# Gate/up phase of the FFN: main loop rewritten as a list of product steps with weight conversion two steps ahead, all engines in manual order

A Trainium2 kernel in Tile, reviewed for correctness before it was run.

## The reference

~~~python
import jax, jax.numpy as jnp
from jax import lax
import numpy as np
D_MODEL = 1024
BATCH = 1
SEQ = 1024
DEPTH = 1
MLA_HEADS = 8
Q_LORA_RANK = 256
KV_LORA_RANK = 128
QK_NOPE_DIM = 64
QK_ROPE_DIM = 32
V_HEAD_DIM = 64
MLA_SCALE = (QK_NOPE_DIM + QK_ROPE_DIM) ** -0.5
Q_BLOCK = 128
RET_HEADS = 8
RET_HEAD_DIM = 64
RET_CHUNK = 128
D_MIX = MLA_HEADS * V_HEAD_DIM + RET_HEADS * RET_HEAD_DIM
D_FF = 2816
ROPE_THETA = 10000.0
EPS = 1e-6
IN_SIZES = (Q_LORA_RANK, KV_LORA_RANK, QK_ROPE_DIM,
            RET_HEADS * RET_HEAD_DIM, RET_HEADS * RET_HEAD_DIM,
            RET_HEADS * RET_HEAD_DIM, RET_HEADS * RET_HEAD_DIM)
D_IN = sum(IN_SIZES)
SPLIT_POINTS = tuple(int(s) for s in np.cumsum(IN_SIZES)[:-1])
kernel_name = "hybrid_mla_retention_macaron_encoder"
def rms_norm(x, g):
    xf = x.astype(jnp.float32)
    y = xf * lax.rsqrt(jnp.mean(xf * xf, axis=-1, keepdims=True) + EPS)
    return (y * g.astype(jnp.float32)).astype(x.dtype)
def swiglu(x, w_gate, w_up, w_down):
    return (jax.nn.silu(x @ w_gate) * (x @ w_up)) @ w_down
def rope(x, pos_f):
    half = x.shape[-1] // 2
    inv = ROPE_THETA ** (-jnp.arange(half, dtype=jnp.float32) / half)
    ang = pos_f[..., None] * inv
    cos = jnp.cos(ang)[:, :, None, :]
    sin = jnp.sin(ang)[:, :, None, :]
    x1 = x[..., :half].astype(jnp.float32)
    x2 = x[..., half:].astype(jnp.float32)
    return jnp.concatenate([x1 * cos - x2 * sin, x1 * sin + x2 * cos], axis=-1).astype(x.dtype)
def mla_group(c_q, c_kv, k_pe_raw, pos_f, q_norm, w_uq, kv_norm, w_ukv):
    B, S, _ = c_q.shape
    H = MLA_HEADS
    q = (rms_norm(c_q, q_norm) @ w_uq).reshape(B, S, H, QK_NOPE_DIM + QK_ROPE_DIM)
    q_nope = q[..., :QK_NOPE_DIM]
    q_pe = rope(q[..., QK_NOPE_DIM:], pos_f)
    kv = (rms_norm(c_kv, kv_norm) @ w_ukv).reshape(B, S, H, QK_NOPE_DIM + V_HEAD_DIM)
    k_nope = kv[..., :QK_NOPE_DIM]
    v = kv[..., QK_NOPE_DIM:]
    k_pe = rope(k_pe_raw[:, :, None, :], pos_f)[:, :, 0]
    nb = S // Q_BLOCK
    def block(args):
        qn, qp = args
        s = (jnp.einsum('bqhd,bkhd->bhqk', qn, k_nope).astype(jnp.float32)
             + jnp.einsum('bqhr,bkr->bhqk', qp, k_pe).astype(jnp.float32))
        p = jax.nn.softmax(s * MLA_SCALE, axis=-1)
        return jnp.einsum('bhqk,bkhd->bqhd', p.astype(v.dtype), v)
    qn_b = q_nope.reshape(B, nb, Q_BLOCK, H, QK_NOPE_DIM).swapaxes(0, 1)
    qp_b = q_pe.reshape(B, nb, Q_BLOCK, H, QK_ROPE_DIM).swapaxes(0, 1)
    out = lax.map(block, (qn_b, qp_b))
    return out.swapaxes(0, 1).reshape(B, S, H * V_HEAD_DIM)
def retention_scan(q, k, v, log_gamma, inclusive):
    B, S, H, d = q.shape
    C = RET_CHUNK
    nc = S // C
    idx = jnp.arange(C, dtype=jnp.float32)
    rel = idx[:, None] - idx[None, :]
    mask = (rel >= 0) if inclusive else (rel > 0)
    d_inner = jnp.where(mask[None], jnp.exp(log_gamma[:, None, None] * jnp.maximum(rel, 0.0)[None]), 0.0)
    q_dec = jnp.exp(log_gamma[None, :] * (idx[:, None] + 1.0))
    k_dec = jnp.exp(log_gamma[None, :] * (C - 1.0 - idx)[:, None])
    c_dec = jnp.exp(log_gamma * C)
    def to_chunks(t):
        return t.reshape(B, nc, C, H, d).swapaxes(0, 1)
    def step(state, inp):
        qc, kc, vc = inp
        s = jnp.einsum('bihd,bjhd->bhij', qc, kc) * d_inner
        inner = jnp.einsum('bhij,bjhe->bihe', s, vc)
        cross = jnp.einsum('bihd,bhde->bihe', qc * q_dec[None, :, :, None], state)
        state = (state * c_dec[None, :, None, None]
                 + jnp.einsum('bjhd,bjhe->bhde', kc * k_dec[None, :, :, None], vc))
        return state, inner + cross
    state0 = jnp.zeros((B, H, d, d), jnp.float32)
    _, out = lax.scan(step, state0, (to_chunks(q), to_chunks(k), to_chunks(v)))
    return out.swapaxes(0, 1).reshape(B, S, H, d)
def retention_group(r_q, r_k, r_v, r_g, pos_f, decay_fwd, decay_bwd):
    B, S, _ = r_q.shape
    shp = (B, S, RET_HEADS, RET_HEAD_DIM)
    q = rope(r_q.reshape(shp), pos_f).astype(jnp.float32)
    k = rope(r_k.reshape(shp), pos_f).astype(jnp.float32) * (RET_HEAD_DIM ** -0.5)
    v = r_v.reshape(shp).astype(jnp.float32)
    lg_f = jax.nn.log_sigmoid(decay_fwd.astype(jnp.float32))
    lg_b = jax.nn.log_sigmoid(decay_bwd.astype(jnp.float32))
    fwd = retention_scan(q, k, v, lg_f, True)
    bwd = jnp.flip(retention_scan(jnp.flip(q, 1), jnp.flip(k, 1), jnp.flip(v, 1), lg_b, False), 1)
    o = fwd + bwd
    mu = jnp.mean(o, axis=-1, keepdims=True)
    var = jnp.mean(jnp.square(o - mu), axis=-1, keepdims=True)
    o = ((o - mu) * lax.rsqrt(var + EPS)).reshape(B, S, RET_HEADS * RET_HEAD_DIM)
    return (jax.nn.silu(r_g.astype(jnp.float32)) * o).astype(r_q.dtype)
def setup_inputs(seed: int = 0) -> dict:
    key = jax.random.key(seed)
    ks = jax.random.split(key, 24)
    f32 = jnp.float32
    def w(k, shape, fan_in):
        return jax.random.normal(k, shape, f32) * (fan_in ** -0.5)
    def gain(k, shape):
        return 1.0 + 0.02 * jax.random.normal(k, shape, f32)
    L = DEPTH
    offset = jax.random.randint(ks[1], (BATCH, 1), 0, 4096, dtype=jnp.int32)
    positions = offset + jnp.arange(SEQ, dtype=jnp.int32)[None, :]
    decay_init = jnp.asarray(np.log(2.0 ** (5.0 + np.arange(RET_HEADS)) - 1.0), f32)
    return {
        "x": jax.random.normal(ks[0], (BATCH, SEQ, D_MODEL), f32),
        "positions": positions,
        "ffn1_norm": gain(ks[2], (L, D_MODEL)),
        "ffn1_w_gate": w(ks[3], (L, D_MODEL, D_FF), D_MODEL),
        "ffn1_w_up": w(ks[4], (L, D_MODEL, D_FF), D_MODEL),
        "ffn1_w_down": w(ks[5], (L, D_FF, D_MODEL), D_FF),
        "mix_norm": gain(ks[6], (L, D_MODEL)),
        "w_in": w(ks[7], (L, D_MODEL, D_IN), D_MODEL),
        "q_norm": gain(ks[8], (L, Q_LORA_RANK)),
        "w_uq": w(ks[9], (L, Q_LORA_RANK, MLA_HEADS * (QK_NOPE_DIM + QK_ROPE_DIM)), Q_LORA_RANK),
        "kv_norm": gain(ks[10], (L, KV_LORA_RANK)),
        "w_ukv": w(ks[11], (L, KV_LORA_RANK, MLA_HEADS * (QK_NOPE_DIM + V_HEAD_DIM)), KV_LORA_RANK),
        "ret_decay_fwd": decay_init[None, :] + 0.05 * jax.random.normal(ks[12], (L, RET_HEADS), f32),
        "ret_decay_bwd": decay_init[None, :] + 0.05 * jax.random.normal(ks[13], (L, RET_HEADS), f32),
        "w_o": w(ks[14], (L, D_MIX, D_MODEL), D_MIX),
        "ffn2_norm": gain(ks[15], (L, D_MODEL)),
        "ffn2_w_gate": w(ks[16], (L, D_MODEL, D_FF), D_MODEL),
        "ffn2_w_up": w(ks[17], (L, D_MODEL, D_FF), D_MODEL),
        "ffn2_w_down": w(ks[18], (L, D_FF, D_MODEL), D_FF),
        "final_norm": gain(ks[19], (D_MODEL,)),
    }
def reference(x, positions, ffn1_norm, ffn1_w_gate, ffn1_w_up, ffn1_w_down, mix_norm, w_in,
              q_norm, w_uq, kv_norm, w_ukv, ret_decay_fwd, ret_decay_bwd, w_o,
              ffn2_norm, ffn2_w_gate, ffn2_w_up, ffn2_w_down, final_norm):
    pos_f = positions.astype(jnp.float32)
    h = x
    for l in range(DEPTH):
        h = h + 0.5 * swiglu(rms_norm(h, ffn1_norm[l]), ffn1_w_gate[l], ffn1_w_up[l], ffn1_w_down[l])
        n = rms_norm(h, mix_norm[l])
        proj = n @ w_in[l]
        c_q, c_kv, k_pe, r_q, r_k, r_v, r_g = jnp.split(proj, SPLIT_POINTS, axis=-1)
        a = mla_group(c_q, c_kv, k_pe, pos_f, q_norm[l], w_uq[l], kv_norm[l], w_ukv[l])
        r = retention_group(r_q, r_k, r_v, r_g, pos_f, ret_decay_fwd[l], ret_decay_bwd[l])
        h = h + jnp.concatenate([a, r], axis=-1) @ w_o[l]
        h = h + 0.5 * swiglu(rms_norm(h, ffn2_norm[l]), ffn2_w_gate[l], ffn2_w_up[l], ffn2_w_down[l])
    return rms_norm(h, final_norm)
_drawn_inputs = setup_inputs
def setup_inputs(seed=0):
    import zlib
    import numpy as np
    out = dict(_drawn_inputs(seed))
    spreads = {}
    factors = {'ffn1_norm': 5.535,
     'mix_norm': 3.334,
     'q_norm': 8.0,
     'kv_norm': 8.0,
     'ffn2_norm': 7.746,
     'final_norm': 2.835}
    for name, (base, spread) in spreads.items():
        noise = np.random.default_rng([zlib.crc32(name.encode()), seed]).standard_normal(out[name].shape)
        drawn = base * np.exp(spread * noise) if base else spread * noise
        out[name] = __import__('jax').numpy.asarray(drawn.astype(out[name].dtype))
    for name, factor in factors.items():
        out[name] = (out[name] * factor).astype(out[name].dtype)
    return out
~~~

## The kernel before

This version passed the check below.

Parts that the change does not touch are left out, as marked.

~~~python
import math
from contextlib import ExitStack
import numpy as np
import concourse.bass as bass
import concourse.tile as tile
from concourse import mybir
from concourse.bass_utils import run_bass_kernel_spmd
from concourse.masks import make_identity
from concourse._compat import with_exitstack
F32 = mybir.dt.float32
F32R = mybir.dt.float32r
BF16 = mybir.dt.bfloat16
I32 = mybir.dt.int32
AF = mybir.ActivationFunctionType
ALU = mybir.AluOpType
AX = mybir.AxisListType
PSUM = bass.MemoryType.PSUM
P = 128
S = 1024
NT = S // P
D = 1024
ND = D // P
DFF = 2816
NF = DFF // P
HA, HR, HD = 8, 8, 64
QL, KVL, RD = 256, 128, 32
QH = HD + RD
NC0 = QL + KVL + RD
C = 256
NCK = S // C
EPS = 1e-6
SCALE = QH ** -0.5
THETA = 10000.0
NROPE = 32
# ... lines 35 to 43 left out
def gap(pool, kb):
    pool.tile([P, kb * 256], F32, name="gap")
def fill_up(pool, size):
    pool.tile([P, size // 4], F32, name="fill", bufs=1)
class Layer:
    def __init__(self, ctx, tc):
        self.tc, self.nc, self.ctx, self.tctx = tc, tc.nc, ctx, ExitStack()
    def split(self, src, hi, lo, eng=None, scale=1.0):
        nc = self.nc
        eng = eng or nc.vector
        if scale == 1.0:
            nc.scalar.copy(out=hi, in_=src)
        else:
            nc.scalar.activation(out=hi, in_=src, func=AF.Copy, scale=scale)
        if scale == 1.0:
            eng.tensor_tensor(out=lo, in0=src, in1=hi.bitcast(F32), op=ALU.subtract)
        else:
            nc.vector.scalar_tensor_tensor(out=lo, in0=src, scalar=scale, in1=hi.bitcast(F32),
                                     op0=ALU.mult, op1=ALU.subtract)
    def rsqrt(self, pool, ss, mult, k, tag, later=False):
        v = self.nc.vector
        a = pool.tile([P, 4, k], F32, name=tag)
        x, y, t, w = (a[:, i] for i in range(4))
        ops = [
            lambda: v.tensor_scalar(out=x, in0=ss, scalar1=mult, scalar2=EPS,
                                    op0=ALU.mult, op1=ALU.add),
            lambda: v.tensor_scalar(out=t.bitcast(I32), in0=x.bitcast(I32), scalar1=1,
                                    scalar2=None, op0=ALU.logical_shift_right),
            lambda: v.tensor_scalar(out=y.bitcast(I32), in0=t.bitcast(I32), scalar1=-1.0,
                                    scalar2=float(0x5F3759DF), op0=ALU.mult, op1=ALU.add),
            lambda: v.tensor_scalar(out=w, in0=x, scalar1=-0.5, scalar2=None, op0=ALU.mult)]
        for _ in range(3):
            if k == 1:
                ops.append(lambda: v.scalar_tensor_tensor(out=t, in0=y, scalar=y, in1=w,
                                                          op0=ALU.mult, op1=ALU.mult))
            else:
                ops.append(lambda: v.tensor_tensor(out=t, in0=y, in1=y, op=ALU.mult))
                ops.append(lambda: v.tensor_tensor(out=t, in0=t, in1=w, op=ALU.mult))
            ops.append(lambda: v.scalar_tensor_tensor(out=y, in0=t, scalar=1.5, in1=y,
                                                      op0=ALU.add, op1=ALU.mult))
        if later:
# ... lines 85 to 93 left out
    def row_squares(self, pool, t, junk):
        nc = self.nc
        s2 = pool.tile([P, 2], F32, name="s2")
# ... lines 97 to 100 left out
        ss = pool.tile([P, 1], F32, name="ss")
        nc.vector.tensor_tensor(out=ss, in0=s2[:, 0:1], in1=s2[:, 1:2], op=ALU.add)
        return ss
    def norm_parts(self, gbc, alloc, x, early):
# ... lines 105 to 111 left out
        def stats(c, later=False):
            if early:
                junk = [self.ps.tile([P, S], F32, name="mm") for _ in range(2)]
            else:
                xns[c] = alloc()
                junk = [xns[c][:, i] for i in range(2)]
            ss = self.small.tile([P, 2], F32, name="ss2", bufs=4)
# ... lines 119 to 124 left out
        def scale(c, half):
# ... lines 126 to 130 left out
            for i in range(2):
                h, r = self.h[:, 2 * c + i, hs], rs[c][:, i:i + 1]
                if half:
                    nc.gpsimd.tensor_tensor(out=xn[:, i, hs], in0=h, in1=gbc[:, hs], op=ALU.mult)
                    v.tensor_scalar(out=xn[:, i, hs], in0=xn[:, i, hs], scalar1=r, scalar2=None,
                                    op0=ALU.mult)
                else:
                    v.scalar_tensor_tensor(out=xn[:, i, hs], in0=h, scalar=r, in1=gbc[:, hs],
                                           op0=ALU.mult, op1=ALU.mult)
                some(1)
        def turn(c, q):
            ps = self.ps.tile([P, 2, 2, P], F32, name="tp")
# ... lines 143 to 151 left out
    def gain_rows(self, pool, gain):
        gbc = pool.tile([P, D], F32, name="gbc", bufs=1)
        self.nc.sync.dma_start(out=gbc, in_=gain.partition_broadcast(P))
        return gbc
    def x_tiles(self, pool):
        return [pool.tile([P, 2, 2, S], F32R, name=f"x{i}") for i in range(ND // 2)]
# ... lines 158 to 161 left out
    def start(self, x):
        nc, tc = self.nc, self.tc
        keep = self.ctx.enter_context(tc.tile_pool(name="keep", bufs=1))
        fill_up(keep, 480)
        self.small = self.ctx.enter_context(tc.tile_pool(name="small", bufs=2))
        self.ps = self.ctx.enter_context(tc.tile_pool(name="ps", bufs=2, space=PSUM))
        fill_up(self.ctx.enter_context(tc.tile_pool(name="edge", bufs=1, side="right")), 480)
        self.h = self.ctx.enter_context(tc.tile_pool(name="h", bufs=1)).tile([P, NT, D], F32,
                                                                             name="h")
        self.xv = x[0].rearrange("(t p) d -> t p d", p=P)
        dram = self.ctx.enter_context(tc.tile_pool(name="dram", bufs=1,
                                                   space=bass.MemoryType.DRAM))
        self.hid = dram.tile([NF // 2, 7, P, 512], F32, name="hid")
        self.wdt = dram.tile([NF // 2, 4, P, 512], F32, name="wdt")
        self.hres = dram.tile([NT, P, D], F32, name="hres")
        self.load_x(0, 1)
        warm = self.small.tile([P, 1], F32, name="warm", bufs=1)
        nc.vector.memset(warm, 0.0)
        nc.scalar.activation(out=warm, in_=warm, func=AF.Silu)
        self.ident = keep.tile([P, P], F32, name="ident")
        make_identity(nc, self.ident)
    def load_x(self, a, b):
        for t in range(a, b):
            self.nc.sync.dma_start(out=self.h[:, t, :], in_=self.xv[t])
    def ffn(self, gain, wg, wu, wd, first, extra=None):
        nc, tc = self.nc, self.tc
        with ExitStack() as ctx:
            self.gate_up(ctx, gain, wg, wu, wd, first)
        if first:
            self.tabs = self.tctx.enter_context(tc.tile_pool(name="tabs", bufs=1))
            fill_up(self.tabs, 32)
        with ExitStack() as ctx:
            self.down(ctx, wd, first, extra)
    def gate_up(self, ctx, gain, wg, wu, wd, first):
        nc, tc, v = self.nc, self.tc, self.nc.vector
        HF = S // 2
        def open_pool(name, bufs=1, side="left"):
            return ctx.enter_context(tc.tile_pool(name=name, bufs=bufs, side=side,
                                                  reuse_waits="tile"))
        epool = open_pool("early")
        early = epool.tile([P, 4, 512], F32, name="early")
# ... lines 203 to 206 left out
        def fetch(n, f):
            raw = raws[n, f] = rpool.tile([P, D], F32, name="raw")
            w = {"g": wg, "u": wu}[n][0]
            nc.sync.dma_start(out=raw.rearrange("p (t n) -> p t n", n=P),
                              in_=w[:, f * P:(f + 1) * P].rearrange("(t p) n -> p t n", p=P))
        h1, h2 = slice(0, 512), slice(512, 1024)
        def combine(f):
            g, u = raws["g", f], raws["u", f]
            s = {k: spool.tile([P, 512], F32, name="s") for k in (1, 3, 2, 4)}
            tt = nc.gpsimd.tensor_tensor
            tt(out=s[1], in0=u[:, h1], in1=u[:, h2], op=ALU.add)
            tt(out=s[2], in0=s[1], in1=g[:, h1], op=ALU.subtract)
            tt(out=s[3], in0=g[:, h1], in1=u[:, h1], op=ALU.subtract)
            tt(out=s[4], in0=g[:, h2], in1=s[2], op=ALU.subtract)
            sums[f] = s
        def convert(f, k):
            src = (raws["g", f][:, h1] if k == "a11" else raws["g", f][:, h2] if k == "a12" else
                   raws["u", f][:, h2] if k == "a22" else sums[f][k])
            w = wpool.tile([P, 2, 512], F32R, name="gu")
            self.split(src, w[:, 0], w[:, 1])
            wts[f, k] = w
        def product(out, f, a, b, start):
            w, x = wts.pop((f, a)), X[b]
            for dt in range(4):
                l, r = w[:, :, dt * P:(dt + 1) * P], x[:, :, dt]
                for i, (p, q) in enumerate(((0, 0), (0, 1), (1, 0))):
                    nc.tensor.matmul(out, l[:, p], r[:, q], start=start and dt == 0 and i == 0,
                                     stop=dt == 3 and i == 2, skip_group_check=True)
        all_ = slice(0, D)
        room = {"u2": ((4, h1), (6, h1)), "u3": ((5, h1), (7, h1)), "up": ((0, all_), (1, all_)),
                "gate1": ((2, h1), (2, h2)), "gate2": ((3, h1), (3, h2)),
                "p1": ((4, h2), (5, h2)), "s": ((6, h2), (7, h2))}
        turns = {}
        def take(name):
# ... lines 241 to 244 left out
        def p1(f):
            banks[f] = [self.ps.tile([P, HF], F32, name="dn")]
            product(banks[f][0], f, "a11", "11", True)
            kept[f, "p1"] = (early[:, 2 * f] if f < 2 else
                             take("p1"))
            nc.scalar.copy(out=kept[f, "p1"], in_=banks[f][0])
        def p2(f):
            product(banks[f][0], f, "a12", "21", False)
            kept[f, "gate1"] = (early[:, 2 * f + 1] if f < 2 else
                                take("gate1"))
            nc.scalar.activation(out=kept[f, "gate1"], in_=banks[f][0], func=AF.Silu)
        def add(out, ps, other):
            v.tensor_tensor(out=out, in0=ps, in1=other, op=ALU.add)
        def p6(f):
            b = self.ps.tile([P, HF], F32, name="tp")
            product(b, f, 2, "t2", True)
            kept[f, "u2"] = take("u2")
            add(kept[f, "u2"], b, kept[f, "p1"])
        def p7(f):
            mm = self.ps.tile([P, S], F32, name="mm")
            banks[f] += [mm[:, h1], mm[:, h2]]
            product(banks[f][1], f, 3, "t3", True)
            kept[f, "u3"] = take("u3")
            add(kept[f, "u3"], banks[f][1], kept[f, "u2"])
        def p5(f):
            product(banks[f][2], f, 1, "t1", True)
            kept[f, "up"] = take("up")
            add(kept[f, "up"][:, h2], banks[f][2], kept[f, "u3"])
        def p4(f):
            product(banks[f][1], f, "a22", "t4", False)
            up = kept[f, "up"]
            add(up[:, h1], banks[f][1], kept[f, "u2"])
            v.tensor_tensor(out=up[:, h1], in0=up[:, h1], in1=kept[f, "gate1"], op=ALU.mult)
        def p3(f):
            product(banks[f][2], f, 4, "22", False)
            up, g = kept[f, "up"], take("gate2")
            add(g, banks[f][2], kept[f, "u2"])
            nc.scalar.activation(out=g, in_=g, func=AF.Silu)
            v.tensor_tensor(out=up[:, h2], in0=up[:, h2], in1=g, op=ALU.mult)
            kept[f, "hidden"] = up
        def store(f):
            up, m = kept[f, "hidden"], f // 2
            nc.sync.dma_start(out=self.hid[m, f % 2], in_=up[:, h1])
            if f % 2:
                nc.sync.dma_start(out=self.hid[m, 2], in_=up[:, h2])
        def hidden_sums(m):
            e, o = kept.pop((2 * m, "hidden")), kept.pop((2 * m + 1, "hidden"))
            s1, s2 = take("s"), take("s")
            tt = nc.gpsimd.tensor_tensor
            tt(out=s1, in0=e[:, h2], in1=o[:, h2], op=ALU.add)
            tt(out=s2, in0=s1, in1=e[:, h1], op=ALU.subtract)
            tt(out=e[:, h2], in0=e[:, h1], in1=e[:, h2], op=ALU.subtract)
            tt(out=e[:, h1], in0=o[:, h1], in1=s2, op=ALU.subtract)
            return [lambda i=i, s=s: nc.sync.dma_start(out=self.hid[m, i], in_=s)
                    for i, s in ((3, s1), (4, s2), (5, e[:, h2]), (6, e[:, h1]))]
        def fetch_down(m):
            b = kept["down"] = epool.tile([P, 4, 512], F32, name="early")
            for i in range(2):
                nc.sync.dma_start(out=b[:, 2 * i:2 * i + 2].rearrange("p k n -> p (k n)"),
                                  in_=wd[0][(2 * m + i) * P:(2 * m + i + 1) * P])
        def down_sums(m):
            b = kept.pop("down")
            tt = nc.gpsimd.tensor_tensor
            tt(out=b[:, 0], in0=b[:, 1], in1=b[:, 0], op=ALU.subtract)
            tt(out=b[:, 1], in0=b[:, 3], in1=b[:, 1], op=ALU.subtract)
            tt(out=b[:, 3], in0=b[:, 3], in1=b[:, 0], op=ALU.subtract)
            tt(out=b[:, 2], in0=b[:, 2], in1=b[:, 3], op=ALU.subtract)
            return [lambda i=i, j=j: nc.sync.dma_start(out=self.wdt[m, i], in_=b[:, j])
                    for i, j in ((0, 0), (1, 3), (2, 1), (3, 2))]
        pools = {}
        def x_block(k):
            pools[k] = tc.tile_pool(name=f"x{k}", bufs=1, reuse_waits="tile")
            pool = pools[k].__enter__()
            ctx.push(pools[k])
            X[k] = pool.tile([P, 2, 4, HF], F32R, name=f"x{k}")
        for k in ("11", "21", "t2", "t3", "t1", "t4"):
            x_block(k)
        with tc.tile_pool(name="gbc", bufs=2, reuse_waits="tile") as gpool:
            if first:
                self.load_x(1, 4)
            gbc = self.gain_rows(gpool, gain[0])
            fetch("g", 0)
            fetch("u", 0)
            if first:
                self.load_x(4, NT)
            else:
                for t in range(NT):
                    nc.sync.dma_start(out=self.hres[t], in_=self.h[:, t])
            fetch("g", 1)
            rs = {}
            def stats(t0, n):
                ss = gpool.tile([P, n], F32, name=f"ssn{n}", bufs=2)
                for i in range(n):
                    junk = self.ps.tile([P, S], F32, name="mm")
# ... lines 339 to 346 left out
            def turn(k, t, src):
                ps = self.ps.tile([P, 4, P], F32, name="tp")
# ... lines 349 to 351 left out
                self.split(ps, dst[:, 0], dst[:, 1])
            convert(0, "a11")
            convert(0, "a12")
            for c in range(2):
                stats(2 * c, 2)
# ... lines 357 to 359 left out
            for t in range(4):
                turn("21", t, self.h[:, t, h2])
            p1(0)
            combine(0)
            stats(4, 4)
            p2(0)
            convert(1, "a11")
            convert(1, "a12")
            tt = lambda eng, o, a, b: eng.tensor_tensor(out=o, in0=a, in1=b, op=ALU.subtract)
            t2s = {}
            for t in range(4):
                lo, hi = self.h[:, t], self.h[:, t + 4]
                scale(t + 4)
                t2s[t] = gpool.tile([P, 512], F32, name="t2", bufs=4)
                tt(v, lo[:, h1], hi[:, h1], lo[:, h1])
                tt(v, t2s[t], hi[:, h2], lo[:, h1])
                turn("t2", t, t2s[t])
                tt(nc.gpsimd, hi[:, h1], hi[:, h2], hi[:, h1])
                tt(nc.gpsimd, lo[:, h2], lo[:, h2], t2s[t])
            p1(1)
            for k in (2, 3):
                convert(0, k)
            for t in range(4):
                turn("t3", t, self.h[:, t + 4, h1])
            p2(1)
            p6(0)
            for t in range(4):
                turn("t1", t, self.h[:, t, h1])
            p7(0)
            for k in (1, "a22"):
                convert(0, k)
            fetch("u", 1)
            for t in range(4):
                turn("t4", t, self.h[:, t, h2])
            p5(0)
            convert(0, 4)
            combine(1)
        x_block("22")
        for t in range(4):
            turn("22", t, self.h[:, t + 4, h2])
        p4(0)
        p3(0)
        def block(f):
            stores = []
            if f + 1 < NF:
                fetch("g", f + 1)
            store(f - 1)
            if f % 2 == 0:
                stores += hidden_sums(f // 2 - 1)
            if f == 2:
                fetch_down(0)
            if f + 1 < NF:
                fetch("u", f + 1)
            if f > 1:
                convert(f, "a11")
            convert(f, 2)
            if f > 1:
                p1(f)
            convert(f, 3)
            p6(f)
            for g in stores:
                g()
            if f > 1:
                convert(f, "a12")
            stores = down_sums(f // 2 if f % 2 else 0) if f > 1 and (f % 2 or f == 2) else []
            p7(f)
            convert(f, 1)
            if f > 1:
                p2(f)
            convert(f, "a22")
            p5(f)
            for g in stores:
                g()
            if f % 2 == 0:
                fetch_down(f // 2)
            convert(f, 4)
            p4(f)
            if f + 1 < NF:
                combine(f + 1)
            p3(f)
        block(1)
        with tc.manual_schedule(engines={nc.gpsimd.engine, nc.sync.engine}):
            for f in range(2, NF):
                block(f)
            store(NF - 1)
            for g in hidden_sums(NF // 2 - 1):
                g()
    def down(self, ctx, wd, first, extra):
        nc, tc = self.nc, self.tc
        v = nc.vector
        tail = not first
        upool = ctx.enter_context(tc.tile_pool(name="u", bufs=1))
        rpool = ctx.enter_context(tc.tile_pool(name="rawd", bufs=3, reuse_waits="tile"))
        wpool = ctx.enter_context(tc.tile_pool(name="wd", bufs=NF // 2 + 1 if tail else 3,
                                               reuse_waits="tile"))
        res = self.xv if first else self.hres
        HF, NM = 512, NF // 2
        u1, u2, u3 = (upool.tile([P, 4, HF], F32, name=f"u{i}") for i in range(3))
        def quadrant(i, j, t):
            return self.h[:, 4 * i + t, j * HF:(j + 1) * HF]
        def operands(m, a, b):
            raw = rpool.tile([P, 2, HF], F32, name="rawd")
            nc.sync.dma_start(out=raw[:, 0], in_=self.hid[m, a])
            if isinstance(b, int):
                src = self.wdt[m, b - 1]
            else:
                r, c = 2 * m + b[0], b[1] * HF
                src = wd[0][r * P:(r + 1) * P, c:c + HF]
            nc.sync.dma_start(out=raw[:, 1], in_=src)
            w = wpool.tile([P, 2, 2, HF], F32R, name="wd")
            self.split(raw.rearrange("p k n -> p (k n)"), w[:, 0].rearrange("p k n -> p (k n)"),
                       w[:, 1].rearrange("p k n -> p (k n)"))
            return w
        def mm(out, w, t, start, stop):
            ts_ = slice(t * P, (t + 1) * P)
            for i, (p, q) in enumerate(((0, 0), (0, 1), (1, 0))):
                nc.tensor.matmul(out, w[:, p, 0, ts_], w[:, q, 1], start=start and i == 0,
                                 stop=stop and i == 2, skip_group_check=True)
        def half_add(out, ps, other):
            v.scalar_tensor_tensor(out=out, in0=ps, scalar=0.5, in1=other, op0=ALU.mult,
                                   op1=ALU.add)
        def add(i, j, t, u):
            q = quadrant(i, j, t)
            nc.gpsimd.tensor_tensor(out=q, in0=q, in1=u[:, t], op=ALU.add)
        def to_quadrant(i, j):
            return lambda t, ps: half_add(quadrant(i, j, t), ps, quadrant(i, j, t))
        def after1(t, ps):
            nc.scalar.activation(out=u1[:, t], in_=ps, func=AF.Copy, scale=0.5)
# ... lines 488 to 499 left out
        for n, (side, on, a, b, after) in enumerate(passes):
            if not on and side == 0:
                banks[0] = [self.ps.tile([P, HF], F32, name=("dn", "tp")[t % 2]) for t in range(4)]
            elif not on:
                ms = [self.ps.tile([P, S], F32, name="mm") for _ in range(2)]
                banks[1] = [ms[t // 2][:, t % 2 * HF:(t % 2 + 1) * HF] for t in range(4)]
            if tail and n == len(passes) - 1:
                ws = [operands(m, a, b) for m in range(NM)]
                for t in range(4):
# ... lines 509 to 512 left out
            for m in range(NM):
                w = operands(m, a, b)
                for t in range(4):
                    mm(banks[side][t], w, t, not on and m == 0, m == NM - 1)
                if n == 0 and m == 2:
                    for t in range(NT):
                        nc.sync.dma_start(out=self.h[:, t], in_=res[t])
                if n == 1 and m == 2 and extra:
                    with tc.tile_pool(name="tab", bufs=1) as pool:
                        extra(pool.tile([P, 2 * D], F32, name="tab"))
            for t in range(4):
                after(t, banks[side][t])
    def tables(self, buf, positions, dec_f, dec_b):
        nc, v = self.nc, self.nc.vector
        n, H2, at = NROPE, 2 * HR, 0
        def scratch(*shape):
# ... lines 529 to 531 left out
            at += size
            return t if len(shape) == 1 else t.rearrange("p (a b) -> p a b", a=shape[0])
        d, a, z, z2 = (scratch(H2) for _ in range(4))
        nc.sync.dma_start(out=d[:, 0:HR], in_=dec_f[0].partition_broadcast(P))
        nc.sync.dma_start(out=d[:, HR:H2], in_=dec_b[0].partition_broadcast(P))
        v.scalar_tensor_tensor(out=a, in0=d, scalar=-1.0, in1=d, op0=ALU.mult, op1=ALU.max)
        nc.scalar.activation(out=z, in_=a, func=AF.Exp, scale=-1.0)
# ... lines 539 to 547 left out
        lg = self.lg = self.tabs.tile([P, H2], F32, name="lg")
        v.scalar_tensor_tensor(out=lg, in0=a, scalar=-2.0, in1=d, op0=ALU.mult, op1=ALU.add)
        pairs = lg.rearrange("p (s g a) -> p s g a", s=2, a=2)
        self.cdec = self.tabs.tile([P, 2, HR // 2], F32, name="cdec")
# ... lines 552 to 556 left out
        lgr = self.lgr = self.tabs.tile([P, HR], F32, name="lgr")
        v.tensor_copy(out=lgr[f_], in_=lg[f_, 0:HR])
        v.tensor_copy(out=lgr[b_], in_=lg[b_, HR:H2])
        i_, dist = scratch(1), scratch(4)
        nc.gpsimd.iota(i_, pattern=[[0, 1]], base=0, channel_multiplier=1,
                       allow_small_or_imprecise_dtypes=True)
        tab = self.kdec = self.tabs.tile([P, 2, H2], F32, name="kdec")
# ... lines 564 to 576 left out
        at += 1
        nc.sync.dma_start(out=pi_.bitcast(I32), in_=positions[0].rearrange("(t p) -> p t", p=P))
        v.tensor_copy(out=pf, in_=pi_.bitcast(I32))
        for f in range(n):
            nc.gpsimd.memset(inv[:, f:f + 1], float(np.float32(THETA ** (-f / n))))
        nc.gpsimd.memset(hp, math.pi / 2)
        self.cos = self.tabs.tile([P, NT, n], F32, name="cos")
        self.sin = self.tabs.tile([P, NT, n], F32, name="sin")
# ... lines 585 to 602 left out
    def masks(self):
        nc, v, lg = self.nc, self.nc.vector, self.lg
        W = C + P
        dpos, dneg = self.rg[:, 1, 0:W], self.rg[:, 2, 0:W]
        nc.gpsimd.iota(dpos, pattern=[[1, W]], base=-P, channel_multiplier=-1,
                       allow_small_or_imprecise_dtypes=True)
        v.tensor_scalar(out=dneg, in0=dpos, scalar1=-1.0, scalar2=0.0, op0=ALU.mult, op1=ALU.max)
# ... lines 610 to 619 left out
    def rope(self, pool, src, dst, cos, sin, nh, half):
        nc, v = self.nc, self.nc.vector
        a = pool.tile([P, nh, 2, half], F32, name="ropeA")
        b = pool.tile([P, nh, 2, half], F32, name="ropeB")
        s4 = src.rearrange("p h (two f) -> p h two f", two=2)
        d4 = dst.rearrange("p h (two f) -> p h two f", two=2)
        for t, table in ((a, cos), (b, sin)):
            tb = table.unsqueeze(1).unsqueeze(1).broadcast_to([P, nh, 2, half])
            v.tensor_tensor(out=t, in0=s4, in1=tb, op=ALU.mult)
        nc.gpsimd.tensor_tensor(out=d4[:, :, 0], in0=a[:, :, 0], in1=b[:, :, 1], op=ALU.subtract)
        nc.gpsimd.tensor_tensor(out=d4[:, :, 1], in0=a[:, :, 1], in1=b[:, :, 0], op=ALU.add)
    def mix(self, mix_norm, w_in, q_norm, w_uq, kv_norm, w_ukv, w_o):
        nc, tc = self.nc, self.tc
        rctx, kctx, xctx, cctx, mctx = (ExitStack() for _ in range(5))
        def open_pool(name, bufs=1, side="right"):
            return tc.tile_pool(name=name, bufs=bufs, side=side)
        with open_pool("edge2") as edge, open_pool("rg") as rg_pool:
            fill_up(edge, 32)
            self.rg = rg_pool.tile([P, NT, HR * HD], F32, name="rg")
            c_pool = cctx.enter_context(open_pool("c", side="left"))
            self.c = c_pool.tile([P, NT, NC0], F32, name="c")
            ret = self.project(mix_norm, w_in, q_norm, kv_norm, rctx, kctx, xctx)
            with open_pool("ret", 2) as pool:
                with tc.manual_schedule():
                    mla = self.mla_prepare(ret.send(pool), w_uq, w_ukv)
                    next(mla)
# ... lines 646 to 651 left out
            with open_pool("qn") as qn_pool, open_pool("rawo", 4) as raws:
                self.qn = qn_pool.tile([P, NT, HA, QH], F32, name="qn")
                with open_pool("mla") as keep:
                    project_out = self.out_project(raws, keep, rg_pool, w_o)
                    with open_pool("vhl") as vpool:
                        try:
                            mla.send((keep, vpool))
# ... lines 659 to 662 left out
                        next(project_out)
                        with open_pool("atts", 2) as small, open_pool("att", 2) as pool:
                            self.attention(small, pool, project_out)
                    for _ in project_out:
                        pass
    def project(self, mix_norm, w_in, q_norm, kv_norm, rctx, kctx, xctx):
        nc, tc = self.nc, self.tc
        w = w_in[0].rearrange("(t p) n -> p t n", p=P)
        CW = 256
        wctx = ExitStack()
        xpool = xctx.enter_context(tc.tile_pool(name="x", bufs=1, side="right"))
        x = self.x_tiles(xpool)
        with (tc.tile_pool(name="gap", bufs=1) as pg, tc.tile_pool(name="w0", bufs=2) as p0,
              tc.tile_pool(name="xn", bufs=2, side="right") as pn):
            gap(pg, 23)
            w0 = p0.tile([P, 2, ND, NC0], F32R, name="w0", bufs=1)
            for dt in range(0, ND, 2):
                raw = p0.tile([P, 2, NC0], F32, name="raw0")
                nc.sync.dma_start(out=raw, in_=w[:, dt:dt + 2, 0:NC0])
                self.split(raw, w0[:, 0, dt:dt + 2], w0[:, 1, dt:dt + 2])
            gbc = self.gain_rows(p0, mix_norm[0])
            stats, scale, turn = self.norm_parts(
                gbc, lambda: pn.tile([P, 2, D], F32, name="xn"), x, False)
            order = (2, 3, 0, 1)
            def products(t):
                ts_ = slice(t * P, (t + 1) * P)
                o = self.ps.tile([P, 512], F32, name="dn")
# ... lines 690 to 694 left out
            stats(order[1])
            for i, c in enumerate(order):
                scale(c, 0)
                scale(c, 1)
                for q in range(4):
                    turn(c, q)
                if i + 2 < len(order):
                    stats(order[i + 2])
                products(2 * c)
                products(2 * c + 1)
        wpool = wctx.enter_context(tc.tile_pool(name="win", bufs=2, side="right"))
        tiles = {}
        def load(ch, dt):
            raw = wpool.tile([P, 2, CW], F32, name="rawin")
            c0 = NC0 + ch * CW
            nc.sync.dma_start(out=raw, in_=w[:, dt:dt + 2, c0:c0 + CW])
            wts = []
            for i in range(2):
                wts.append(wpool.tile([P, 2, CW], F32R, name="win", bufs=5))
# ... lines 714 to 716 left out
        for ch in range(8):
            if ch % 2 == 0:
                ms = [self.ps.tile([P, S], F32, name="mm") for _ in range(2)]
                os_ = [ms[t // 4][:, (t % 4) * CW:(t % 4 + 1) * CW] for t in range(NT)]
            else:
                ms = [self.ps.tile([P, 512], F32, name=("dn", "tp")[i % 2]) for i in range(4)]
                os_ = [ms[t // 2][:, (t % 2) * CW:(t % 2 + 1) * CW] for t in range(NT)]
            for dt in range(ND):
                if dt % 2 == 0:
                    wt = load(ch, dt)
                if ch == 7 and dt == 6:
                    ret = self.retention(xpool)
                    next(ret)
# ... lines 730 to 738 left out
            if ch == 0:
                self.rq, self.rk, self.mask, self.rv = (
                    ctx.enter_context(tc.tile_pool(name=nm, bufs=1)).tile([P, HR, k], F32, name=nm)
# ... lines 742 to 748 left out
            for t in range(NT):
# ... lines 750 to 754 left out
                elif kind == 2:
                    vv = self.rv[:, t, cs].rearrange("p (h d) -> p h d", h=nh)
                    nc.scalar.copy(out=self.rv[:, t, cs], in_=os_[t])
                    mu = self.small.tile([P, nh], F32, name="mu")
# ... lines 759 to 767 left out
    def retention(self, xpool):
# ... lines 769 to 772 left out
        def carve(name, dtype, *names):
            buf = xpool.tile([P, 4 * S], dtype, name=name, bufs=1)
# ... lines 775 to 788 left out
        def transposes(src, hp, half, ps=None):
            cs = slice(hp * P, (hp + 1) * P)
            if ps is None:
                ps = self.ps.tile([P, 512], F32, name="tp")
# ... lines 793 to 841 left out
        def states(hp, ps=None):
            if ps is None:
                ps = self.ps.tile([P, 512], F32, name="tp")
# ... lines 845 to 874 left out
        def scores(h, half, c):
            k, q = kTs[h // 2, half], qz[half][h % 2]
            if c == 0:
                ps = self.ps.tile([P, S], F32, name="mm")
# ... lines 879 to 885 left out
        def masked(h, half, c):
# ... lines 887 to 889 left out
            sf = take("sw", R2, C) if whole(h) else pool.tile([P, R2, C], F32, name="sf", bufs=2)
# ... lines 891 to 898 left out
        def cross(h, half):
            q = qz[half][h % 2]
            u = us[h, half] = self.ps.tile([P, 512], F32, name="dn")
# ... lines 902 to 930 left out
        def output(h, half):
            ot = units[h, half] = pool.tile([P, 512], F32, name="ot")
# ... lines 933 to 935 left out
        def back(h, half):
            ot = units.pop((h, half))
            ps = self.ps.tile([P, 512], F32, name="tp")
# ... lines 939 to 945 left out
        def square(hp, half):
            sq = sums[hp, half] = pool.tile([P, 4, P], F32, name="sq", bufs=1)
            queues["act"].append((("sq", hp, half), lambda: nc.scalar.activation(
                out=sq, in_=place(self.rq, hp, half), func=AF.Square)))
        def total(hp, half):
            need("act", ("sq", hp, half))
            if half == 0:
                sums[hp] = self.small.tile([P, 2, 4, 2], F32, name="ss16")
# ... lines 954 to 982 left out
        ps = self.ps.tile([P, S], F32, name="mm")
# ... lines 984 to 990 left out
        states(0, self.ps.tile([P, S], F32, name="mm")[:, 0:512])()
# ... lines 992 to 994 left out
        places["shl"].append(pool.tile([P, S], F32R, name="shl", bufs=1))
        places["qdec"].append(pool.tile([P, C], F32, name="qdec", bufs=1))
        qdist = pool.tile([P, C], F32, name="qdist", bufs=1)
# ... lines 998 to 1004 left out
        for i in range(-1, n + 7):
            now, past, old = unit(i), unit(i - 1), unit(i - 2)
            if i == n - 2:
                yield xpool.tile([P, 4 * S], F32, name="x0", bufs=1)
# ... lines 1009 to 1058 left out
    def low_rank_norms(self, pool, q_norm, kv_norm):
# ... lines 1060 to 1064 left out
        s2 = self.small.tile([P, 2, NT], F32, name="ss16")
        for t in range(NT):
            sq = pool.tile([P, QL], F32, name="ropeA")
# ... lines 1068 to 1081 left out
    def mla_prepare(self, raw, w_uq, w_ukv):
        nc, v, c = self.nc, self.nc.vector, self.c
        NQ = HA * QH
# ... lines 1085 to 1091 left out
        def transposes(col, tiles, rows=P):
            ps = self.ps.tile([P, 512], F32, name="tp")
# ... lines 1094 to 1098 left out
        def cq(u):
            ps = transposes(0, [(2 * u + i, j) for i in range(2) for j in range(2)])
            cqTs[u] = qpool.tile([P, 2, 2, 2, P], F32R, name="cqT")
            dst = cqTs[u].rearrange("p s i j n -> p s (i j n)")
            self.split(ps, dst[:, 0], dst[:, 1])
        wv = pool.tile([P, 2, HA * HD], F32R, name="wv", bufs=1)
        wq = qpool.tile([P, 2, 2, NQ], F32R, name="wq", bufs=1)
        again = pool.tile([P, S], F32, name="rawm", bufs=1)
# ... lines 1107 to 1114 left out
        self.ckvT = keep.tile([P, 2, S], F32R, name="ckvT")
        self.wk = keep.tile([P, 2, HA * HD], F32R, name="wk")
        self.kT = [keep.tile([P, 2, S], F32R, name=f"kT{i}") for i in range(2)]
        self.vhl = vpool.tile([P, NT, HA, 2, HD], F32R, name="vhl")
# ... lines 1119 to 1127 left out
        def queries(t):
            cqT = cqTs[t // 2]
            q_ps = self.ps.tile([P, S], F32, name="mm")[:, 32:32 + NQ]
# ... lines 1131 to 1139 left out
        def values(t):
            ts_ = slice(t * P, (t + 1) * P)
            v_ps = self.ps.tile([P, 512], F32, name="dn")
# ... lines 1143 to 1160 left out
    def attention(self, small, pool, after):
# ... lines 1162 to 1170 left out
        def keys(hp):
            tmp = pool.tile([P, S], F32, name="k2", bufs=1)
            second[hp] = tmp
            for half in range(2):
                hs = slice(half * 512, (half + 1) * 512)
                ps = self.ps.tile([P, 512], F32, name="dn")
# ... lines 1177 to 1182 left out
        def queries(h, halves=(0, 1)):
            if halves[0] == 0:
                qTs[h] = pool.tile([P, 2, S], F32R, name="qTa")
            qT = qTs[h]
            for half in halves:
                ps = self.ps.tile([P, 512], F32, name="tp")
# ... lines 1189 to 1194 left out
        def scores(h, t):
            kT, qT = self.kT[h % 2], qTs[h]
            ts_ = slice(t * P, (t + 1) * P)
            ps = self.ps.tile([P, S], F32, name="mm")
# ... lines 1199 to 1202 left out
            mx = small.tile([P, 1], F32, name="mx", bufs=4)
            v.tensor_reduce(out=mx, in_=ps, axis=AX.X, op=ALU.min)
            pr = pool.tile([P, S], F32, name="pr")
            if t % 2 == 0:
                sums[h, t // 2] = small.tile([P, 2], F32, name="sum", bufs=6)
# ... lines 1208 to 1210 left out
        def flip(h, t):
            pr = pts.pop((h, t))
            if t % 2 == 0:
                pts[h, "T", t // 2] = pool.tile([P, 2, NT, 2 * P], F32R, name="pT")
            pT = pts[h, "T", t // 2]
            for half in range(2):
                ps = self.ps.tile([P, 512], F32, name="tp")
# ... lines 1218 to 1224 left out
        def values(h, u):
            pT = pts.pop((h, "T", u))
            ps = self.ps.tile([P, 512], F32, name="dn")
# ... lines 1228 to 1233 left out
            ot = small.tile([P, 2 * P], F32, name="ota")
            nc.scalar.copy(out=ot, in_=o)
            pts[h, "O", u] = ot
        def finish(h, u):
            ot = pts.pop((h, "O", u))
            ps = self.ps.tile([P, 512], F32, name="dn")
            for j in range(2):
                nc.tensor.transpose(ps[:, j * P:(j + 1) * P], ot[:, j * P:(j + 1) * P], self.ident)
            on = small.tile([P, 2, HD], F32, name="ona")
            v.tensor_reduce(out=on, in_=ps[:, 0:2 * P].rearrange("p (j s e) -> p j e s", j=2, s=2),
                            axis=AX.X, op=ALU.add)
            ri = small.tile([P, 2], F32, name="ri", bufs=6)
# ... lines 1246 to 1271 left out
    def out_project(self, raws, keep, rg_pool, w_o):
        nc, tc, v = self.nc, self.tc, self.nc.vector
        w = w_o[0].rearrange("(t p) n -> p t n", p=P)
        CW = 256
        NCH = D // CW
        mixed = self.qn.rearrange("p t (g a) d -> p t g (a d)", a=2)
        def fetch(ch):
            out = []
            for dt in range(0, ND, 2):
                out.append(raws.tile([P, 2, CW], F32, name="rawo"))
                nc.sync.dma_start(out=out[-1], in_=w[:, dt:dt + 2, ch * CW:(ch + 1) * CW])
            return out
        def weights(ch):
            if ch % 2:
                t = rg_pool.tile([P, 2, ND, CW], F32R, name="rg")
                return t[:, 0], t[:, 1]
            return [keep.tile([P, ND, CW], F32R, name=nm) for nm in ("ckvT", "kT0")]
# ... lines 1289 to 1296 left out
        ms = [keep.tile([P, 2, ND, P], F32R, name="kT1")]
        def transposes(t):
            for half in (1, 0):
                ps = self.ps.tile([P, 512], F32, name="tp")
# ... lines 1301 to 1308 left out
        with ExitStack() as ctx:
            ms += [ctx.enter_context(tc.tile_pool(name=f"m{t}", bufs=1)).tile(
                [P, 2, ND, P], F32R, name=f"m{t}") for t in range(1, NT)]
            transposes(1)
            for ch in range(NCH):
                if ch + 1 < NCH:
                    raw = fetch(ch + 1)
                for t in range(NT):
                    o = self.ps.tile([P, 512], F32, name="dn")
# ... lines 1318 to 1329 left out
    def final(self, gain, out):
        nc, tc = self.nc, self.tc
        ov = out[0].rearrange("(t p) d -> t p d", p=P)
        with tc.tile_pool(name="fin", bufs=4, side="right") as pool:
            gbc = self.gain_rows(pool, gain)
            for t in (4, 5, 6, 7, 0, 1, 2, 3):
                xn = pool.tile([P, D], F32, name="fo")
# ... lines 1337 to 1363 left out
_INS = ["x", "positions", "ffn1_norm", "ffn1_w_gate", "ffn1_w_up", "ffn1_w_down", "mix_norm",
        "w_in", "q_norm", "w_uq", "kv_norm", "w_ukv", "ret_decay_fwd", "ret_decay_bwd", "w_o",
        "ffn2_norm", "ffn2_w_gate", "ffn2_w_up", "ffn2_w_down", "final_norm"]
def kernel(**inputs):
# ... lines 1368 to 1370 left out
    for name in _INS:
        a = np.ascontiguousarray(inputs[name])
        arrays[f"in_{name}"] = a
        args.append(nc.dram_tensor(f"in_{name}", a.shape, mybir.dt.from_np(a.dtype),
                                   kind="ExternalInput").ap())
    args.append(nc.dram_tensor("out_0", (1, S, D), F32, kind="ExternalOutput").ap())
# ... lines 1377 to 1381 left out
~~~

## The change

The rewrite keeps TensorE fed during the gate and up products. It flattens each block into seven product steps, converts the weights for a step two steps before it runs, and fixes the order of every engine with `tc.manual_schedule()`. The last multiply of each hidden tile is deferred past the next conversion so that VectorE serves the weights first. Hidden sums, down-weight sums and their stores move to steps where GpSimd and the sync queue have room.

~~~diff
--- before.py
+++ after.py
@@ -279,10 +279,10 @@
             product(banks[f][2], f, 4, "22", False)
             up, g = kept[f, "up"], take("gate2")
             add(g, banks[f][2], kept[f, "u2"])
             nc.scalar.activation(out=g, in_=g, func=AF.Silu)
-            v.tensor_tensor(out=up[:, h2], in0=up[:, h2], in1=g, op=ALU.mult)
             kept[f, "hidden"] = up
+            return [lambda: v.tensor_tensor(out=up[:, h2], in0=up[:, h2], in1=g, op=ALU.mult)]
         def store(f):
             up, m = kept[f, "hidden"], f // 2
             nc.sync.dma_start(out=self.hid[m, f % 2], in_=up[:, h1])
             if f % 2:
@@ -397,54 +397,64 @@
         x_block("22")
         for t in range(4):
             turn("22", t, self.h[:, t + 4, h2])
         p4(0)
-        p3(0)
-        def block(f):
-            stores = []
-            if f + 1 < NF:
-                fetch("g", f + 1)
-            store(f - 1)
-            if f % 2 == 0:
-                stores += hidden_sums(f // 2 - 1)
-            if f == 2:
-                fetch_down(0)
-            if f + 1 < NF:
-                fetch("u", f + 1)
-            if f > 1:
-                convert(f, "a11")
-            convert(f, 2)
-            if f > 1:
-                p1(f)
-            convert(f, 3)
-            p6(f)
-            for g in stores:
-                g()
-            if f > 1:
-                convert(f, "a12")
-            stores = down_sums(f // 2 if f % 2 else 0) if f > 1 and (f % 2 or f == 2) else []
-            p7(f)
-            convert(f, 1)
-            if f > 1:
-                p2(f)
-            convert(f, "a22")
-            p5(f)
-            for g in stores:
-                g()
-            if f % 2 == 0:
-                fetch_down(f // 2)
-            convert(f, 4)
-            p4(f)
-            if f + 1 < NF:
-                combine(f + 1)
-            p3(f)
-        block(1)
-        with tc.manual_schedule(engines={nc.gpsimd.engine, nc.sync.engine}):
-            for f in range(2, NF):
-                block(f)
-            store(NF - 1)
-            for g in hidden_sums(NF // 2 - 1):
-                g()
+        p3(0)[0]()
+        fetch("g", 2)
+        convert(1, 2)
+        fetch("u", 2)
+        convert(1, 3)
+        p6(1)
+        p7(1)
+        convert(1, 1)
+        convert(1, "a22")
+        p5(1)
+        convert(1, 4)
+        p4(1)
+        combine(2)
+        p3(1)[0]()
+        steps = [(g, f, k) for f in range(2, NF) for g, k in (
+            (p1, "a11"), (p6, 2), (p7, 3), (p2, "a12"), (p5, 1), (p4, "a22"), (p3, 4))]
+        with tc.manual_schedule():
+            late, stores = [], []
+            for n in (0, 1):
+                convert(*steps[n][1:])
+            for n, (g, f, k) in enumerate(steps):
+                if g is p1:
+                    if f + 1 < NF:
+                        fetch("g", f + 1)
+                    store(f - 1)
+                if n + 2 < len(steps):
+                    convert(*steps[n + 2][1:])
+                for c in late:
+                    c()
+                late = g(f) or []
+                if g is p6:
+                    if f + 1 < NF:
+                        fetch("u", f + 1)
+                    if f == 2:
+                        fetch_down(0)
+                    stores = hidden_sums(f // 2 - 1) if f % 2 == 0 else []
+                    if f % 2 and f > 3:
+                        stores = down_sums(f // 2)
+                elif g is p2:
+                    for c in stores:
+                        c()
+                    if f % 2 == 0 and f > 2:
+                        fetch_down(f // 2)
+                elif g is p7:
+                    if f + 1 < NF:
+                        combine(f + 1)
+                elif g is p4 and f in (2, 3):
+                    for c in down_sums(f - 2):
+                        c()
+                    if f == 2:
+                        fetch_down(1)
+        for c in late:
+            c()
+        store(NF - 1)
+        for c in hidden_sums(NF // 2 - 1):
+            c()
     def down(self, ctx, wd, first, extra):
         nc, tc = self.nc, self.tc
         v = nc.vector
         tail = not first
~~~

## The check

The check is the build for the chip, then a run in the instruction-level simulator with its race detector on. The run must end, and the outputs must be finite and agree with the reference within bounds. The ways it can end:

A. it passes
B. a data race: two accesses to the same memory (SBUF, PSUM or DRAM) that nothing orders, a PSUM bank conflict among them
C. a semaphore race: a wait that different increments can meet, or an increment or clear that is not ordered with a wait and can change what the wait sees
D. deadlock or hang: instructions wait on each other for ever, whether the build finds the cycle, the simulator stops, or the run times out
E. NaN or inf turns up in an output or on the way
F. wrong values: finite, but they differ from the reference by more than the check allows
G. a read of memory that was never written or still holds another tile's data, or an access out of bounds
H. the build refuses the kernel: no space, an operand or instruction that the hardware rules do not allow, or a check of the builder such as low-precision accumulation
I. the chip stops the program with an error

## The review, before the run

**DRAM buffer `hid` (least trusted).** The readers are in `down`: `nc.sync.dma_start(out=raw[:, 0], in_=self.hid[m, a])`, for every m in 0..10 and the seven Winograd operands a = 0..6. The writers are `store(f)` for slots 0 (even f), 1 and 2 (odd f), and `hidden_sums(m)` for slots 3 to 6.

Counting `store` calls before the change: `block(1)` gave `store(0)`, blocks 2..21 gave `store(1)` to `store(20)`, and the tail gave `store(21)`. That is 22 calls.

After the change, `block(1)` is unrolled as `fetch("g", 2)`, `convert(1, 2)`, `fetch("u", 2)` and so on, with no store. The loop starts at f = 2 with `store(f - 1)`, hence `store(1)`. The tail still calls `store(NF - 1)`. That is 21 calls, and `store(0)` is gone.

`hid[0, 0]` therefore has no writer in either FFN. `hidden_sums(0)` fills only slots 3 to 6, so nothing else covers it. Slot 0 is the A11 operand, which a seven-product scheme must use. The DMA brings NaN fill into `raw`, `split` spreads it over hi and lo, and the matmuls put it into the accumulators, `u` tiles and `h`.

**Order of `store` and `late`.** `p3(f)` now returns `up[:, h2] *= g`, which runs in the next step. That step is `p1(f+1)`, where `store(f - 1)` is issued before `for c in late: c()`. For odd f, `store` also sends `up[:, h2]` to `hid[m, 2]`.

Dependencies follow program order, so the DMA takes the value without its gate and the multiply waits for it. This hits f = 3, 5, ..., 19. f = 1 is safe through `p3(1)[0]()`, and f = 21 is safe because `late` runs before the final store. Alone it gives finite, wrong values. `hidden_sums` runs at `p6`, after `late`, and sees the right data.

**`wts` slots.** At step n, tiles n, n+1 and n+2 are live, so three buffers suffice. The pool size is in an omitted line. The prologue already holds three live tiles (`1,a12`, `0,2`, `0,3`), which makes three likely. With two, the conversion for step n+2 would wait for product n to free a slot.

**`s` slots.** `combine(f+1)` now follows `p7(f)`, when sums 2, 3 and 1 are converted but sum 4 is not. With four slots GpSimd waits for `convert(f, 4)` two steps later. Nothing on ACT, DVE or PE before that conversion needs a later GpSimd instruction, so no cycle forms.

**Raw weights.** `fetch("u", f+1)` at `p6` follows `convert(f, "a12")`, so the last read of `g(f)` is already issued. Three slots are enough.

**`early` with one buffer.** `fetch_down(0)`, `down_sums(0)` with its stores, `fetch_down(1)`, `down_sums(1)` at `p4(3)`, then `fetch_down(2)` at `p2(4)`: each release precedes the next first write. m reaches 10, so `wdt` is complete.

**`take` regions of `h`.** `up(f)` reuses `up(f-2)` at `p5(f)`. The sums and their DMAs are issued by `p2(f)`, earlier. `gate2`, `u2`, `u3`, `gate1` and `p1` each have two turns and are read before reuse.

**PSUM.** `dn`, `tp` and `mm` with two buffers fill eight banks. The product order per f is unchanged, and each accumulating pair keeps its own bank. This fits the Trainium skill page "PSUM — Partial Sum Buffer", which says that a group's first matmul clears the bits of the whole bank in the quadrants it writes. The mid-group reads are ordered by the framework.

**Shapes, dtypes, hardware rules.** No operand form is new. Race detection has nothing to object to, since program order yields tracked waits.

The missing writer dominates. It could be reported as the unwritten read itself or as NaN. Because the simulator only fills such memory with NaN, a non-finite value is the likelier first report.

Chances: A 2%, B 2%, C 1%, D 6%, E 49%, F 10%, G 28%, H 1%, I 1%.

Forecast: E.

## The result

The version produced NaN or inf.

~~~text
NonfiniteError: hid_75 has 65536 nan elements, 100%
~~~

## The repair

A later version passed the same check. Against the failing version:

~~~diff
--- before.py
+++ after.py
@@ -394,18 +394,19 @@
             p5(0)
             convert(0, 4)
             combine(1)
         x_block("22")
         for t in range(4):
             turn("22", t, self.h[:, t + 4, h2])
         p4(0)
         p3(0)[0]()
         fetch("g", 2)
+        store(0)
         convert(1, 2)
         fetch("u", 2)
         convert(1, 3)
         p6(1)
         p7(1)
         convert(1, 1)
         convert(1, "a22")
         p5(1)
         convert(1, 4)
@@ -416,23 +417,24 @@
             (p1, "a11"), (p6, 2), (p7, 3), (p2, "a12"), (p5, 1), (p4, "a22"), (p3, 4))]
         with tc.manual_schedule():
             late, stores = [], []
             for n in (0, 1):
                 convert(*steps[n][1:])
             for n, (g, f, k) in enumerate(steps):
                 if g is p1:
                     if f + 1 < NF:
                         fetch("g", f + 1)
-                    store(f - 1)
                 if n + 2 < len(steps):
                     convert(*steps[n + 2][1:])
                 for c in late:
                     c()
+                if g is p1:
+                    store(f - 1)
                 late = g(f) or []
                 if g is p6:
                     if f + 1 < NF:
                         fetch("u", f + 1)
                     if f == 2:
                         fetch_down(0)
                     stores = hidden_sums(f // 2 - 1) if f % 2 == 0 else []
                     if f % 2 and f > 3:
                         stores = down_sums(f // 2)
~~~

## Which parts matter

Each of these was run through the same check:

- only the part of the repair at lines 403 to 403 (from `convert(1, 2)`) of the failing version: gave wrong values ("output 0 (1, 1024, 1024): relative error 8.916e-01 (under 2e-2 is asked for); farthest at (0, 664, 200): 8.722010612487793 for -8.583148002624512")
- only the part of the repair at lines 425 to 425 (from `store(f - 1)`) of the failing version: produced NaN or inf, as before
- only the part of the repair at lines 430 to 430 (from `late = g(f) or []`) of the failing version: produced NaN or inf, as before
- the repair without its part at lines 403 to 403 (from `convert(1, 2)`) of the failing version: produced NaN or inf, as before
- the repair without its part at lines 425 to 425 (from `store(f - 1)`) of the failing version: passed the check
- the repair without its part at lines 430 to 430 (from `late = g(f) or []`) of the failing version: produced NaN or inf, as before

## Why

Two faults are present. The first gives the message; the second is hidden behind it.

**The missing store.** `down` reads the slots of `hid` with `nc.sync.dma_start(out=raw[:, 0], in_=self.hid[m, a])`; the list of passes that gives `a` stands in lines left out. Slots 0 to 2 are filled only by `store(f)`, and slots 3 to 6 only by `hidden_sums(m)`. Before the change, `block(f)` called `store(f - 1)` for f = 1 to 21 and the tail called `store(NF - 1)`, so all 22 tiles were stored.

The change unrolls `block(1)` by hand and leaves out its `store(0)`. The new loop starts at f = 2 with `store(1)`. That leaves 21 calls, and `hid[0, 0]` has no writer.

The simulator fills unwritten memory with NaN. One slot is `[P, 512]`, which is 128 × 512 = 65536 elements. This matches "hid_75 has 65536 nan elements, 100%". All of `hid` would be 11 × 7 × 65536 elements, so the 100% is taken over one slot's worth. What the number 75 stands for is not shown, nor in which FFN the report was made; already in the first, the slot has no writer.

**The store ahead of the deferred multiply.** `p3(f)` now returns the multiply of `up[:, h2]` by the gate, and it runs as `late` in the next step. That step is `p1(f + 1)`, where `store(f - 1)` stands before `for c in late:`. For an odd tile, `store` also sends `up[:, h2]` to `hid[m, 2]`.

The DMA is earlier in code order, so it takes the half without its gate, and the multiply follows. Tiles 3, 5, ..., 19 are hit, which are nine values of m, 1 to 9. Tile 1 is safe because `p3(1)[0]()` runs at once. Tile 21 is safe because the last `late` runs before `store(NF - 1)`.

**The repair, by its runs.**
- `store(0)` alone removes the NaN and leaves a relative error of 8.916e-01. The repair without it still gives NaN. It cures the first fault, because it adds the missing writer.
- `store(f - 1)` placed after the `late` loop cures the second. It is needed together with `store(0)`.
- Removing the old `store(f - 1)` is not needed: the repair without that part passed. There each of tiles 1 to 20 is stored twice, and for the odd tiles from 3 to 19 the later store overwrites the half without its gate. Dropping the first saves the repeated DMAs.
- Removing the old store alone, or leaving out the new one while the old is removed, gives NaN. In both cases tiles 1 to 20 are no longer stored at all.

Both needed lines correct the data. Neither merely silences the check. The 8.916e-01 is the error of the second fault by itself. No run had the moved store together with the missing `store(0)` and a finite fill, so the error that the first fault would give in finite values was not measured.

## On a chip

Yes, on the code alone: nothing writes `hid[0, 0]`, so a chip would compute with whatever that DRAM held (what it holds is not shown). The half stored without its gate would also give wrong values there, since the order of the code asks for exactly that; the simulator run with only `store(0)` added shows the wrong values.

## The review in hindsight

The forecast was right. What decided it was the count of calls: "That is 22 calls." against "That is 21 calls, and `store(0)` is gone.", followed by the check that `hidden_sums(0)` fills only slots 3 to 6.

The review also found the second fault, named the tiles it hits ("f = 3, 5, ..., 19") and predicted "Alone it gives finite, wrong values." The run with only `store(0)` added bears this out.

One detail is looser than the result. The review followed the NaN through `raw`, `split` and the matmuls, whereas the message names `hid` itself. It had allowed for a report on the unwritten read, and the letter does not depend on this.

## What to carry to other kernels

When a loop trip is unrolled by hand or a loop is rewritten with a new start, count every side effect of the old body over all trips, and set the count against the slots that a later phase reads. When an operation is turned into a deferred closure, find every reader of its result and check that the closure runs before each of them in code order. A scheduler that tracks dependencies will faithfully keep a wrong order, and a NaN from one fault can hide wrong values from another.
